# A change to a kernel

A Trainium2 kernel in Tile for eight cores. Each change is traced through the code before it is run; then its result is given, and at the end why.

## The inputs

From the reference program:

~~~python
D_MODEL = 1024
BATCH = 1
SEQ = 512
DEPTH = 2
GRID_W = 64
CTX_LEN = 256
Q_BLOCK = 128
EPS = 1e-6
ROPE_THETA = 10000.0
DA_HEADS = 4
DA_QK_DIM = 64
DA_V_DIM = 2 * DA_QK_DIM
DA_WIDTH = DA_HEADS * DA_V_DIM
GQ_HEADS = 8
GQ_KV_HEADS = 2
GQ_GROUP = GQ_HEADS // GQ_KV_HEADS
GQ_DIM = 128
GQ_WIDTH = GQ_HEADS * GQ_DIM
HY_WIDTH = 512
HY_ORDER = 2
HY_SHORT = 3
HY_EMB = 33
HY_BANDS = (HY_EMB - 1) // 2
HY_FFN = 64
HY_TARGET = 1e-2
HY_FAST_PCT = 0.3
HY_SLOW_PCT = 1.5
HY_MAX_DECAY = math.log(HY_TARGET) / HY_FAST_PCT
HY_MIN_DECAY = math.log(HY_TARGET) / HY_SLOW_PCT
HY_U = (HY_ORDER + 1) * HY_WIDTH
D_MIX = DA_WIDTH + GQ_WIDTH + HY_WIDTH
COL_SIZES = (DA_HEADS * 2 * DA_QK_DIM, DA_HEADS * 2 * DA_QK_DIM, DA_WIDTH, DA_WIDTH,
             GQ_WIDTH, GQ_KV_HEADS * GQ_DIM, GQ_KV_HEADS * GQ_DIM, GQ_WIDTH,
             HY_U, HY_WIDTH)
D_IN = sum(COL_SIZES)
kernel_name = 'hymba_style_diffattn_gqa_hyena_dit'
~~~

The reference program's inputs, by name, type and shape, before any split over the cores:

~~~text
x: bfloat16 [1, 512, 1024]
c: bfloat16 [1, 1024]
ctx: bfloat16 [1, 256, 1024]
c_ctx: bfloat16 [1024]
ada_w: bfloat16 [2, 1024, 3072]
ada_b: bfloat16 [2, 3072]
norm_g: bfloat16 [2, 1024]
w_in: bfloat16 [2, 1024, 6656]
w_out: bfloat16 [2, 2048, 1024]
da_lambda: bfloat16 [2, 4, 64]
da_subln_g: bfloat16 [2, 128]
gq_q_g: bfloat16 [2, 128]
gq_k_g: bfloat16 [2, 128]
gq_out_g: bfloat16 [2, 1024]
hy_short_w: bfloat16 [2, 3, 1536]
hy_short_b: bfloat16 [2, 1536]
hy_w1: bfloat16 [2, 33, 64]
hy_b1: bfloat16 [2, 64]
hy_w2: bfloat16 [2, 64, 64]
hy_b2: bfloat16 [2, 64]
hy_w3: bfloat16 [2, 64, 64]
hy_b3: bfloat16 [2, 64]
hy_w4: bfloat16 [2, 64, 1024]
hy_freq: bfloat16 [2, 64]
hy_bias: bfloat16 [2, 512]
hy_out_g: bfloat16 [2, 512]
final_g: bfloat16 [1024]
~~~

## The kernel

This version passes the check below. Parts that the changes do not touch are left out, as marked.

~~~python
import math
import numpy as np
import concourse.bass as bass
import concourse.tile as tile
from concourse import mybir
dt = mybir.dt
F32, BF, F16, F32R = dt.float32, dt.bfloat16, dt.float16, dt.float32r
AF = mybir.ActivationFunctionType
ALU = mybir.AluOpType
AX = mybir.AxisListType
PSUM = bass.MemoryType.PSUM
EPS = 1e-6
HYS = 64.0
GROUPS = [list(range(8))]
LX, LC = 512, 256
def input_shard_spec():
    c8 = ("core_a", "core_b", "hbm")
    return {
        "ada_w": (None, None, c8),
        "ada_b": (None, c8),
        "gq_out_g": (None, c8),
        "hy_bias": (None, c8),
        "hy_out_g": (None, c8),
    }
def _rope_tables(L, head_dim):
    rows = L // 64
    row = np.repeat(np.arange(rows), 64).astype(np.float32)
    col = np.tile(np.arange(64), rows).astype(np.float32)
    ad = head_dim // 2
    inv = (np.float32(10000.0) ** (-np.arange(0, ad, 2, dtype=np.float32) / np.float32(ad))).astype(np.float32)
    ar = row[:, None] * inv[None]
    ac = col[:, None] * inv[None]
    cos = np.concatenate([np.cos(ar), np.cos(ar), np.cos(ac), np.cos(ac)], 1)
    sin = np.concatenate([np.sin(ar), np.sin(ar), np.sin(ac), np.sin(ac)], 1)
    return cos.T.astype(np.float32), sin.T.astype(np.float32)
def _rot(head_dim):
    R = np.zeros((128, 128), np.float32)
    h = head_dim // 4
    for base in range(0, 128, 2 * h):
        for i in range(h):
            R[base + i + h, base + i] = -1.0
            R[base + i, base + i + h] = 1.0
    return R
# ... lines 44 to 54 stand in the diff
    f = np.linspace(1e-4, 15, 16, dtype=np.float32)[None]
    a = (f * w).astype(np.float32)
    return np.concatenate([t, np.cos(a), -np.sin(a)], -1).astype(np.float32).T
def _decay(L):
    t = np.linspace(0.0, 1.0, L, dtype=np.float32)[:, None]
    lo = math.log(1e-2) / 1.5
    hi = math.log(1e-2) / 0.3
    d = np.linspace(lo, hi, 512, dtype=np.float32)
    return np.exp(-t * np.abs(d)[None]).astype(np.float32)
def kernel(tc, ins, outs):
    nc = tc.nc
    V, S, T, G = nc.vector, nc.scalar, nc.tensor, nc.gpsimd
    out = outs[0]
    pid = nc.partition_id()
    half = pid % 2
    head = pid // 2
    grp = pid // 4
    def f32(ap):
        return ap.bitcast(F32)
# ... lines 74 to 81 stand in the diff
    d_cst = nc.inline_tensor(np.ascontiguousarray(cst), name="k_cst")
    d_id16 = nc.inline_tensor(ident.astype(np.float16), name="k_id16")
    d_idb = nc.inline_tensor(ident.astype(ml_dtypes.bfloat16), name="k_idb")
    d_rg = nc.inline_tensor(np.ascontiguousarray(np.stack([cosg, sing], 1)), name="k_rg")
# ... lines 86 to 92 stand in the diff
    with ExitStack() as es:
        P1 = es.enter_context(tc.tile_pool(name="one", bufs=1))
        P2 = es.enter_context(tc.tile_pool(name="two", bufs=2))
        P4 = es.enter_context(tc.tile_pool(name="four", bufs=4))
        PM = es.enter_context(tc.tile_pool(name="pm", bufs=4, space=PSUM))
        PS = es.enter_context(tc.tile_pool(name="ps2", bufs=2, space=PSUM))
        def mm(shape=(128, 512), d=F32, name="mm"):
            return PM.tile(list(shape), d, tag="mm", name=name)
        def s2(shape=(128, 1024), d=F32, name="s2"):
            return PS.tile(list(shape), d, tag="s2", name=name)
        stgs, R = [], {}
        def staging(name, items):
            n = 0
            for nm, cnt in items:
                R[nm] = (len(stgs), n)
                n += cnt
# ... lines 109 to 118 stand in the diff
            eng.dma_start(out=stgs[g][0][r:r + n, c0:c1], in_=src)
        def col(name, i=0, n=1, p=slice(0, 128)):
            g, r = R[name]
            return stgs[g][2][p, r + i:r + i + n]
        idb = P1.tile([128, 128], BF, name="idb")
        ld(nc.sync, "c", 8, ins["c"][:, :].rearrange("o (k p) -> (o k) p", p=128))
        ld(nc.scalar, "cc", 8, ins["c_ctx"][:].rearrange("(k p) -> k p", p=128))
        ld(nc.scalar, "ada_b", 6, ins["ada_b"][:, :].rearrange("l (j p) -> (l j) p", p=128))
        nc.sync.dma_start(out=idb[:], in_=d_idb[:, :])
        ld(nc.scalar, "norm_g", 16, ins["norm_g"][:, :].rearrange("l (j p) -> (l j) p", p=128))
        xin = [P1.tile([128, 2, 1024], BF, tag=t, name="xin_" + t) for t in ("hck", "PtG", "rd")]
        adw = [P1.tile([128, 8, 384], BF, tag="hxk", name="adw0")]
        nc.sync.dma_start(out=adw[0][:], in_=ins["ada_w"][0].rearrange("(k p) c -> p k c", p=128))
        nc.sync.dma_start(out=xin[0][:], in_=ins["ctx"][0].rearrange("(t p) c -> p t c", p=128))
        for i in range(2):
            nc.sync.dma_start(out=xin[1 + i][:], in_=ins["x"][0, 256 * i:256 * i + 256, :].rearrange("(t p) c -> p t c", p=128))
        cst_t = P1.tile([128, 384], F32R, name="cst")
        nc.scalar.dma_start(out=f32(cst_t[:]), in_=d_cst[:, :])
        identr, rotg, rotd = (cst_t[:, 128 * i:128 * i + 128] for i in range(3))
# ... lines 138 to 144 stand in the diff
        ld(nc.gpsimd, "sub_g", 2, ins["da_subln_g"][:, :])
        ld(nc.gpsimd, "final_g", 8, ins["final_g"][:].rearrange("(j p) -> j p", p=128))
        sw_ = ins["hy_short_w"][:, :, :].rearrange("l j c -> (l j) c")
        sb_ = ins["hy_short_b"][:, :]
        ld(nc.gpsimd, "wA", 6, sw_[:, bass.ds(pid * 64 + 512, 64)], 0, 64)
        ld(nc.gpsimd, "wA", 6, sw_[:, bass.ds(pid * 64, 64)], 64, 128)
        ld(nc.gpsimd, "wB", 6, sw_[:, bass.ds(pid * 64 + 1024, 64)], 0, 64)
        ld(nc.gpsimd, "bA", 2, sb_[:, bass.ds(pid * 64 + 512, 64)], 0, 64)
        ld(nc.gpsimd, "bA", 2, sb_[:, bass.ds(pid * 64, 64)], 64, 128)
        ld(nc.gpsimd, "bB", 2, sb_[:, bass.ds(pid * 64 + 1024, 64)], 0, 64)
        ld(nc.gpsimd, "ho_g", 2, ins["hy_out_g"][:, :], 64, 128)
        def const(name, val, d):
            t = P1.tile([128, 128], d, name=name)
            V.memset(f32(t[:]) if d == F32R else t[:], val)
            return t
# ... lines 160 to 167 stand in the diff
        def load_win(l, names):
            w = ins["w_in"][l].rearrange("(k p) c -> p k c", p=128)
            offs = {"kg": [grp * 128 + 3072], "qg": [pid * 128 + 2048], "gg": [pid * 128 + 3584],
                    "ka": [head * 128 + 512], "qa": [head * 128], "ga": [head * 128 + 1536],
                    "v": [grp * 128 + 3328, head * 128 + 1024],
                    "hA": [pid * 64 + 5120, pid * 64 + 4608], "hB": [pid * 64 + 5632, pid * 64 + 6144]}
            for nm in names:
                n = 256 if nm == "v" else 128
                pool = P2 if nm in ("kg", "ka", "v") else P1
                t = pool.tile([128, 8, n], BF, tag="w_" + nm, name=f"w_{nm}{l}")
                W[nm, l] = t
                o = offs[nm]
                step = n // len(o)
                for i, off in enumerate(o):
                    dsy(out=t[:, :, step * i:step * i + step], in_=w[:, :, bass.ds(off, step)])
        def load_wout(l):
            w = ins["w_out"][l]
            a = P1.tile([128, 8, 1024], BF, tag="wo_a", name=f"wo_a{l}")
            b = P1.tile([128, 8, 1024], BF, tag="wo_b", name=f"wo_b{l}")
            W["wo", l] = (b, a)
# ... lines 188 to 230 stand in the diff
            T.transpose(pt[:, 0:n], t[:, :], idb[0:n, 0:n])
            c = P1.tile([128, n], F32, name=f"cols{i}")
            V.tensor_copy(out=c[:], in_=pt[:, 0:n])
            stgs[i][2] = c
        to_cols(0)
        NLE = "natural_log_exp_and_others"
        S.preload_act_table_set(NLE)
        sth = P1.tile([128, 16], F32, name="sth")
        V.tensor_scalar(out=sth[:], in0=col("c", 0, 16), scalar1=-80.0, scalar2=None, op0=ALU.max)
        S.activation(sth[:], sth[:], AF.Exp, scale=-1.0)
        V.tensor_scalar(out=sth[:], in0=sth[:], scalar1=1.0, scalar2=None, op0=ALU.add)
        V.reciprocal(sth[:], sth[:])
        sil = P1.tile([128, 16], F32, name="sil")
        V.tensor_tensor(out=sil[:], in0=sth[:], in1=col("c", 0, 16), op=ALU.mult)
        silb = P1.tile([128, 2, 16], F16, name="silb")
        V.tensor_copy(out=silb[:, 0], in_=sil[:])
# ... lines 247 to 271 stand in the diff
        for g, tiles in ((0, [(0, 0), (0, 1)]), (1, [(1, 0), (1, 1), (2, 0), (2, 1)])):
# ... lines 273 to 285 stand in the diff
        for k in range(8):
            px = mm((128, 256), F32, "pxc")
            for t in range(2):
                T.matmul(px[:, 128 * t:128 * t + 128], lhsT=xn[0][:, t, 128 * k:128 * k + 128], rhs=identr, start=True, stop=True)
            if k % 2:
                V.tensor_scalar(out=hck[:, k], in0=px[:], scalar1=A1[:, k, 1:2], scalar2=SH[:, k, 1:2], op0=ALU.mult, op1=ALU.add)
            else:
                S.activation(hck[:, k], px[:], AF.Identity, scale=A1[:, k, 1:2], bias=SH[:, k, 1:2])
        for k in range(8):
            px = mm((128, 512), F32, "pxx")
            for t in range(4):
                T.matmul(px[:, 128 * t:128 * t + 128], lhsT=xn[1][:, t, 128 * k:128 * k + 128], rhs=identr, start=True, stop=True)
            if k % 2:
# ... lines 299 to 304 stand in the diff
        hg = P1.tile([128, 6], F32, name="hg")
        V.tensor_scalar(out=hg[:, 0:2], in0=col("go_g", 0, 2), scalar1=0.5, scalar2=None, op0=ALU.mult)
        for l in range(2):
            li = 0.8 - 0.6 * math.exp(-0.3 * l)
# ... lines 309 to 344 stand in the diff
            f, nat = (HCM if ctx else HXM)[l]
            w = 16 if ctx else 32
            def get(k):
                a = f(k)
                return a[:, :, bass.ds(half * w, w)] if qhalf else a
            return get
        def proj(w, get, n):
            p = mm((128, 512), F32, "pj")
            for k in range(8):
                T.matmul(p[:, 0:n], lhsT=w[:, k, :], rhs=get(k), start=(k == 0), stop=(k == 7))
            return p
        def gate_of(p, n, tag, pr=slice(0, 128)):
            th = P1.tile([128, 512], F32, tag="th", name="th")
            EPL["th"] = S.activation(th[pr, 0:n], p[pr, 0:n], AF.Tanh, scale=0.5)
            g = P1.tile([128, n], F16, tag=f"{tag}{n}", name=tag)
            V.scalar_tensor_tensor(out=g[pr], in0=th[pr, 0:n], scalar=1.0, in1=p[pr, 0:n], op0=ALU.add, op1=ALU.mult)
            return g, th
        def short_conv(l, p, nm, np_, n, ctx):
            wn, bn = ("wA", "bA") if nm == "hA" else ("wB", "bB")
            pr = slice(0, np_)
            taps = [col(wn, 3 * l + j, 1, pr) for j in range(3)]
            d = P1.tile([np_, n], F32, tag=f"c{nm}{n}", name=f"c{nm}")
            S.activation(d[:], p[pr, 0:n], AF.Identity, bias=col(bn, l, 1, pr), scale=taps[1])
            V.scalar_tensor_tensor(out=d[:, 1:n], in0=p[pr, 0:n - 1], scalar=taps[0], in1=d[:, 1:n], op0=ALU.mult, op1=ALU.add)
            V.scalar_tensor_tensor(out=d[:, 0:n - 1], in0=p[pr, 1:n], scalar=taps[2], in1=d[:, 0:n - 1], op0=ALU.mult, op1=ALU.add)
            return d
        def gates(l, ctx):
            n = LC if ctx else LX
            full, hq = mv(l, ctx), mv(l, ctx, True)
            p = proj(W["gg", l], full, n)
            gG, _ = gate_of(p, n, "gG")
            p = proj(W["ga", l], hq, n // 2)
            gA, _ = gate_of(p, n // 2, "gA")
            p = proj(W["hB", l], full, n)
            gH, th = gate_of(p, n, "gH", slice(64, 128))
            cB = short_conv(l, p, "hB", 64, n, ctx)
            p = proj(W["hA", l], full, n)
            cA = short_conv(l, p, "hA", 128, n, ctx)
            ut = P1.tile([64, n], F16, tag=f"ut{n}", name="ut")
            V.tensor_tensor(out=ut[:], in0=cA[0:64, :], in1=cB[:], op=ALU.mult)
            ST[l, ctx] = dict(gG=gG, gA=gA, gH=gH, cA=cA, ut=ut, n=n)
            return th
# ... lines 387 to 395 stand in the diff
            t = P1.tile([128, 512], F32, tag="lnt", name="lnt")
            n = int(np.prod(dst.shape[1:]))
            S.activation(t[:, 0:n], src, AF.Ln, bias=e[:, i:i + 1], scale=scale)
            S.activation(dst, t[:, 0:n], AF.Exp, scale=-0.5)
        def rope_to(qn, n, rot, cos, sin, dsts):
            pr_ = mm((128, 512), F32, "pr")
            T.matmul(pr_[:, 0:n], lhsT=rot, rhs=qn[:, 0:n], start=True, stop=True)
            t1 = P1.tile([128, 512], F32, tag="t1", name="t1")
            t2 = P1.tile([128, 512], F32, tag="t2", name="t2")
            sh = (lambda a: a) if len(cos.shape) == 2 else (lambda a: a.rearrange("p (r j) -> p r j", r=8))
            V.tensor_tensor(out=sh(t1[:, 0:n]), in0=sh(f32(qn[:, 0:n])), in1=cos, op=ALU.mult)
            V.tensor_tensor(out=sh(t2[:, 0:n]), in0=sh(pr_[:, 0:n]), in1=sin, op=ALU.mult)
            for d, sl in dsts:
                V.tensor_tensor(out=d, in0=t1[sl, 0:n], in1=t2[sl, 0:n], op=ALU.add)
        KV = {}
        def alloc_kv(l):
            KV[l] = (P2.tile([128, 768], F32R, tag="kgT", name=f"kgT{l}"),
                     P2.tile([128, 768], F32R, tag="kaT", name=f"kaT{l}"),
                     P2.tile([128, 6, 256], F16, tag="vsb", name=f"vsb{l}"))
        def keys(l, ctx):
            n = LC if ctx else LX
            b = 512 if ctx else 0
            kgT, kaT, vsb = KV[l]
# ... lines 419 to 425 left out
            rs = P1.tile([128, 512], F32, tag="rsk", name="rsk")
# ... lines 427 to 471 left out
        def queries_a(l, ctx):
            n = (LC if ctx else LX) // 2
            p = proj(W["qa", l], mv(l, ctx, True), n)
            if ctx:
                S.mul(q0[0:64, 256:384], p[0:64, 0:n], 0.125)
                S.mul(q1[64:128, 256:384], p[64:128, 0:n], 0.125)
            else:
                qn = P2.tile([128, 512], F32R, tag="qn", name="qna")
                S.mul(qn[:, 0:n], p[:, 0:n], 0.125)
                c, s = (rd[:, i].rearrange("p (r f) -> p r f", r=8)[:, :, bass.ds(half * 32, 32)] for i in range(2))
                rope_to(qn, n, rotd, c, s, [(q0[0:64, 0:256], slice(0, 64)), (q1[64:128, 0:256], slice(64, 128))])
        neglam = []
        def lambdas():
            lp = P1.tile([128, 2, 2, 64], F32, tag="th", name="lp")
            lv = lamb[:, :, :].rearrange("p (l i t) c -> p l i t c", l=2, i=2)
# ... lines 487 to 492 left out
            S.activation(le[:], ls[:], AF.Exp, bias=z[:])
            for l in range(2):
                li = 0.8 - 0.6 * math.exp(-0.3 * l)
                t = P1.tile([128, 1], F32, name=f"nlam{l}")
                V.tensor_tensor(out=t[:], in0=le[:, 2 * l + 1:2 * l + 2], in1=le[:, 2 * l:2 * l + 1], op=ALU.subtract)
                V.tensor_scalar(out=t[:], in0=t[:], scalar1=-li, scalar2=None, op0=ALU.add)
                neglam.append(t)
        HF = {}
# ... lines 501 to 518 stand in the diff
            pn = mm((128, 64), F32, "pn")
            for st in range(nt):
# ... lines 521 to 551 stand in the diff
        def exchange(recv, send):
            with tc.collective(replica_groups=GROUPS, shared_outs=[recv], sems=1) as cc:
                inc = cc.remote_dma_broadcast_einops(recv, send, remote_sem=cc.sems[0], rearrange="R p S f -> S p R f")
                cc.wait_inc(cc.sems[0], inc, acquire=[recv])
        def slabs(ctx):
            if ctx:
                s = P1.tile([128, 8, 144], F16, tag="snd_g", name="snd_c")
                r = P1.tile([128, 8, 144], F16, tag="rcv_g", name="rcv_c")
                return [(t[:, :, 0:64], t[:, :, 64:80], t[:, :, 80:144]) for t in (s, r)], (s, r)
            o = []
            for t in ("snd", "rcv"):
                o.append((P1.tile([128, 8, 128], F16, tag=t + "_h", name=t + "_h")[:], P1.tile([128, 8, 32], F16, tag=t + "_a", name=t + "_a")[:],
                          P1.tile([128, 8, 128], F16, tag=t + "_g", name=t + "_g")[:]))
# ... lines 565 to 567 left out
        def hyena(l, ctx, snd):
# ... lines 569 to 572 left out
            D = dc if ctx else dx
            H = HF[l, ctx]
# ... lines 575 to 577 left out
            us = P1.tile([128, 4, 64], F16, tag="us", name="us")
# ... lines 579 to 585 left out
            t1, t2 = tt[:, 0], tt[:, 1]
# ... lines 587 to 595 left out
            zh = P1.tile([128, 512], F32, tag="zh", name="zh")
# ... lines 597 to 635 left out
        def gq_attn(l, ctx, snd):
            st_ = ST[l, ctx]
            n, qT, sc = st_["n"], st_["qT"], st_["sclq"]
            kgT, _, vsb = KV[l]
# ... lines 640 to 656 left out
        def da_attn(l, ctx, snd):
            st_ = ST[l, ctx]
            n = st_["n"] // 2
            _, kaT, vsb = KV[l]
# ... lines 661 to 663 left out
            Pt = P1.tile([128, 6, 256], F16, tag="PtD", name="PtD")
            for t in range(n // 128):
                sl = slice(b0 + 128 * t, b0 + 128 * t + 128)
                Pa, ma = softmax_rows(q0[:, sl], kaT, c0, c1, None, "a")
                Pb, mb = softmax_rows(q1[:, sl], kaT, c0, c1, None, "b")
                V.tensor_tensor(out=mb[:, 1:2], in0=mb[:, 3:4], in1=neglam[l][:], op=ALU.mult)
                V.tensor_scalar(out=Pa[:, 0:nk], in0=Pa[:, 0:nk], scalar1=ma[:, 3:4], scalar2=None, op0=ALU.mult)
                V.scalar_tensor_tensor(out=Pa[:, 0:nk], in0=Pb[:, 0:nk], scalar=mb[:, 1:2], in1=Pa[:, 0:nk], op0=ALU.mult, op1=ALU.add)
                to_keys(Pa, Pt, t, nk)
            nj = nk // 128
            O = mm((128, 512), F32, "Oa")
            for j in range(nj):
                T.matmul(O[:, 0:n], lhsT=vsb[:, c0 // 128 + j, 128:256], rhs=Pt[:, j, 0:n], start=(j == 0), stop=(j == nj - 1))
            sq = P2.tile([128, 512], F32R, tag="sqk", name="sqd")
            S.activation(sq[:, 0:n], O[:, 0:n], AF.Square)
            pm_ = mm((128, 512), F32, "pmd")
# ... lines 680 to 686 stand in the diff
            pm_ = mm((128, 96), F32, "pst")
            for r in range(8):
                T.matmul(pm_[:, 0:w], lhsT=s1024[:], rhs=rcv[:, r, w:2 * w].bitcast(BF), start=(r == 0), stop=(r == 7))
            rs = P1.tile([128, 64], F32, tag="rst" + nm, name="rst")
            rsq(rs[:, 0:w], pm_[:, 0:w], i, scale)
            return rs
        def out_ha(l, ctx, rh, ra):
# ... lines 694 to 696 left out
            rs = rms_scale(rh, w, 2, "h", 2.0)
            mh = P1.tile([128, 4, 64], F16, tag="mh", name="mh")
            rv = rh.rearrange("p (i t) f -> p i t f", t=2)
            for t in range(2):
                pr = slice(64 * t, 64 * t + 64)
                V.tensor_tensor(out=mh[pr, :, 0:w], in0=rv[pr, :, t, 0:w], in1=rs[pr, 0:w].unsqueeze(1).to_broadcast([64, 4, w]), op=ALU.mult)
            py = mm((128, 8, w), F32, "pyr")
            for j in range(8):
                for i in range(4):
                    T.matmul(py[:, j], lhsT=b[:, 4 + i, 128 * j:128 * j + 128], rhs=mh[:, i, 0:w], start=(i == 0), stop=False)
                for h in range(4):
                    T.matmul(py[:, j], lhsT=b[:, h, 128 * j:128 * j + 128], rhs=ra[:, 2 * h:2 * h + 2, :], start=False, stop=(h == 3))
            t = P1.tile([128, 8, 64], F32, tag="yg", name="yg")
# ... lines 710 to 712 left out
        def out_g(l, ctx, rg_):
# ... lines 714 to 716 left out
            rs = rms_scale(rg_, w, 0, "g")
            gs = P1.tile([128, 8, 64], F32, tag="hxt", name="gs")
            V.tensor_tensor(out=gs[:, :, 0:w], in0=rs[:, 0:w].unsqueeze(1).to_broadcast([128, 8, w]),
                            in1=adall[l][2][:, :, int(ctx):int(ctx) + 1].to_broadcast([128, 8, w]), op=ALU.mult)
            t = P1.tile([128, 8, 64], F32, tag="yg", name="yg2")
# ... lines 722 to 729 left out
        def norm_own(ctx):
            w = 32 if ctx else 64
            xs = xT[:, :, 64:96] if ctx else xT[:, :, 0:64]
            sq = P1.tile([128, 8, 64], F32R, tag="zh", name="sqx")
# ... lines 734 to 739 left out
            rs = P1.tile([128, 64], F32, tag="rsx", name="rsx")
            rsq(rs[:, 0:w], pm_[:, 0:w])
            return xs, rs[:, 0:w].unsqueeze(1).to_broadcast([128, 8, w]), w
        def next_h(ctx):
            A1, SH, _ = adall[1]
            i = int(ctx)
            xs, rb, w = norm_own(ctx)
            t = P1.tile([128, 8, 64], F32, tag="hxt", name="hxt")
            V.tensor_tensor(out=t[:, :, 0:w], in0=xs, in1=A1[:, :, i:i + 1].to_broadcast([128, 8, w]), op=ALU.mult)
            V.tensor_tensor(out=t[:, :, 0:w], in0=t[:, :, 0:w], in1=rb, op=ALU.mult)
            hl = P1.tile([128, 8, w], F16, tag=f"hl{i}", name=f"hl{i}")
            V.tensor_tensor(out=hl[:], in0=t[:, :, 0:w], in1=SH[:, :, i:i + 1].to_broadcast([128, 8, w]), op=ALU.add)
            h = P1.tile([128, 8, 8, w], F16, tag="hc" if ctx else "wo_a", name=f"hall{i}")
            with tc.collective(replica_groups=GROUPS, shared_outs=[h[:]], sems=1) as cc:
                inc = cc.remote_dma_broadcast_einops(h[:].rearrange("p r k f -> p r (k f)"), hl[:].rearrange("p k f -> p (k f)"), remote_sem=cc.sems[0], repeat="R p f -> S p R f")
                cc.wait_inc(cc.sems[0], inc, acquire=[h[:]])
            nat = P1.tile([128, 8, 8 * w], F16, tag="hck" if ctx else "hxk", name=f"hnat{i}")
            for kk in range(2):
                V.tensor_copy(out=nat[:, 4 * kk:4 * kk + 4, :].rearrange("p k (r f) -> p k r f", r=8), in_=h[:].rearrange("p r k f -> p k r f")[:, 4 * kk:4 * kk + 4])
            (HCM if ctx else HXM)[1] = (lambda k: h[:, :, k, :], nat)
        xT = P1.tile([128, 8, 96], F32, name="xT")
        for kk in range(2):
            px = mm((128, 4, 96), BF, "px")
# ... lines 763 to 769 stand in the diff
        alloc_kv(0)
        keys(0, True)
        queries_g(0, True)
        queries_a(0, True)
        lambdas()
        make_filter(0, True)
        (sc, rc), (sct, rct) = slabs(True)
        gq_attn(0, True, sc[2])
        da_attn(0, True, sc[1])
        hyena(0, True, sc[0])
        exchange(rct[:], sct[:])
        keys(0, False)
        queries_g(0, False)
        queries_a(0, False)
        load_wout(0)
        make_filter(0, False)
        (sx, rx), _ = slabs(False)
        hyena(0, False, sx[0])
        exchange(rx[0], sx[0])
        da_attn(0, False, sx[1])
        exchange(rx[1], sx[1])
        out_ha(0, True, rc[0], rc[1])
        out_g(0, True, rc[2])
        next_h(True)
        load_win(1, ("kg", "ka", "v"))
        gq_attn(0, False, sx[2])
        exchange(rx[2], sx[2])
        load_win(1, ("gg", "ga", "hB", "hA", "qg", "qa"))
        out_ha(0, False, rx[0], rx[1])
        make_filter(1, False)
        out_g(0, False, rx[2])
        next_h(False)
        alloc_kv(1)
        keys(1, True)
        th = gates(1, False)
        phase(1, th)
        keys(1, False)
        queries_g(1, False)
        queries_a(1, False)
        load_wout(1)
# ... lines 810 to 818 left out
        xs, rb, w = norm_own(False)
        t = P1.tile([128, 8, 64], F32, tag="hxt", name="xft")
        V.tensor_tensor(out=t[:], in0=xs, in1=col("final_g", 0, 8).unsqueeze(2).to_broadcast([128, 8, 64]), op=ALU.mult)
        ob = P1.tile([128, 8, 64], BF, tag="hl0", name="ob")
        V.tensor_tensor(out=ob[:], in0=t[:], in1=rb, op=ALU.mult)
        pf = mm((64, 8, 128), BF, "pf")
        for k in range(8):
            T.transpose(pf[:, k, :], ob[:, k, :], idb[:, :])
        orow = P1.tile([64, 1024], BF, tag="yg", name="orow")
        V.tensor_copy(out=orow[:], in_=pf[:].rearrange("p k c -> p (k c)"))
        ev = P1.tile([64, 8, 1024], BF, tag="wo_b", name="ev")
        with tc.collective(replica_groups=GROUPS, shared_outs=[ev[:]], sems=1) as cc:
            inc = cc.remote_dma_broadcast_einops(ev[:], orow[:], remote_sem=cc.sems[0], repeat="R p f -> S p R f")
            cc.wait_inc(cc.sems[0], inc, acquire=[ev[:]])
        nc.sync.dma_start(out=out[0].rearrange("(r p) c -> p r c", p=64), in_=ev[:])
~~~

## The check

Each version is built for the chip and then run in the instruction-level simulator with its race detector on. The run must end, and the outputs must be finite and agree with the reference within bounds. A version can fail by a data race, a semaphore race, a deadlock, NaN or inf, wrong values, a read of memory that it has not written, or a refusal by the build. The simulator fills memory that was never written with NaN and refuses most reads of bytes that still belong to an earlier tile. Tile gives a tile its slot at its first write; tiles of one tag take their slots in the order in which the code first writes them, while other ready work may be reordered; a deadlock over slots is found when the kernel is built.

## Change 1, to the kernel above

~~~diff
--- before.py
+++ after.py
@@ -44,11 +44,12 @@
 def _dft(L):
     k = np.arange(L, dtype=np.float64)
     s = np.arange(L, dtype=np.float64)
-    ang = np.pi * np.mod((2 * s[:, None] + 1) * (2 * k[None] + 1), 8 * L) / (4 * L)
-    th = np.pi * (2 * k + 1) / (2 * L)
-    cw = np.cos(th / 2).reshape(L // 128, 128).T
-    sw = np.sin(th / 2).reshape(L // 128, 128).T
-    return np.cos(ang).astype(np.float16), np.sin(ang).astype(np.float16), cw.astype(np.float32), sw.astype(np.float32)
+    odd = 2 * k[None] + 1
+    ang = np.pi * np.mod((2 * s[:, None] + 1) * odd, 8 * L) / (4 * L)
+    an0 = np.pi * np.mod(s[:, None] * odd, 4 * L) / (2 * L)
+    def tab(f, a):
+        return f(a).astype(np.float16).reshape(L // 128, 128, L).transpose(1, 0, 2).reshape(128, -1)
+    return np.cos(ang).astype(np.float16), np.sin(ang).astype(np.float16), np.concatenate([tab(np.cos, an0), tab(np.sin, an0)], 1)
 def _zfeat(L):
     t = np.linspace(0.0, 1.0, L, dtype=np.float32)[:, None]
     w = (2.0 * math.pi * np.arange(L, dtype=np.float32)[:, None] / L).astype(np.float32)
@@ -74,8 +75,8 @@
     cosg, sing = _rope_tables(LX, 128)
     cosd1, sind1 = _rope_tables(LX, 64)
     cosd, sind = np.concatenate([cosd1, cosd1], 0), np.concatenate([sind1, sind1], 0)
-    C2x, S2x, cwx, swx = _dft(512)
-    C2c, S2c, cwc, swc = _dft(256)
+    C2x, S2x, Fx = _dft(512)
+    C2c, S2c, Fc = _dft(256)
     import ml_dtypes
     ident = np.eye(128, dtype=np.float32)
     cst = np.concatenate([ident, _rot(128), _rot(64)], 1)
@@ -86,7 +87,7 @@
     d_rd = nc.inline_tensor(np.ascontiguousarray(np.stack([cosd, sind], 1)), name="k_rd")
     d_dx = nc.inline_tensor(np.ascontiguousarray(np.stack([C2x, S2x], 0)), name="k_dx")
     d_dc = nc.inline_tensor(np.ascontiguousarray(np.stack([C2c, S2c], 0)), name="k_dc")
-    d_tw = nc.inline_tensor(np.ascontiguousarray(np.concatenate([cwx, swx, cwc, swc], 1)), name="k_tw")
+    d_f = nc.inline_tensor(np.ascontiguousarray(np.concatenate([Fx, Fc], 1)), name="k_f")
     d_z = nc.inline_tensor(np.ascontiguousarray(np.concatenate([_zfeat(512), _zfeat(256)], 1)), name="k_z")
     d_dec = nc.inline_tensor(np.ascontiguousarray(np.concatenate([_decay(512), _decay(256)], 0)), name="k_dec")
     from contextlib import ExitStack
@@ -109,10 +110,10 @@
             t = P1.tile([n, 128], BF, name=name)
             stgs.append([t, n, None])
             return t
-        stA = staging("stgA", (("c", 8), ("cc", 8), ("ada_b", 6), ("norm_g", 16)))
+        stA = staging("stgA", (("c", 8), ("cc", 8), ("ada_b", 6), ("norm_g", 16),
+                               ("b1", 1), ("b2", 1), ("b3", 1), ("fr", 1)))
         stB = staging("stgB", (("final_g", 8), ("q_g", 2), ("k_g", 2), ("go_g", 2), ("sub_g", 2),
-                               ("wA", 6), ("bA", 2), ("wB", 6), ("bB", 2), ("ho_g", 2),
-                               ("b1", 1), ("b2", 1), ("b3", 1), ("fr", 1)))
+                               ("wA", 6), ("bA", 2), ("wB", 6), ("bB", 2), ("ho_g", 2)))
         V.memset(stB[:], 0.0)
         def ld(eng, name, n, src, c0=0, c1=128):
             g, r = R[name]
@@ -138,7 +139,7 @@
         id16 = P1.tile([128, 128], F16, name="id16")
         nc.scalar.dma_start(out=id16[:], in_=d_id16[:, :])
         for nm, key in (("b1", "hy_b1"), ("b2", "hy_b2"), ("b3", "hy_b3"), ("fr", "hy_freq")):
-            ld(nc.gpsimd, nm, 1, ins[key][:, :].rearrange("(o l) i -> o (l i)", o=1))
+            ld(nc.scalar, nm, 1, ins[key][:, :].rearrange("(o l) i -> o (l i)", o=1))
         ld(nc.gpsimd, "q_g", 2, ins["gq_q_g"][:, :])
         ld(nc.gpsimd, "k_g", 2, ins["gq_k_g"][:, :])
         ld(nc.gpsimd, "go_g", 2, ins["gq_out_g"][:, :])
@@ -160,8 +161,8 @@
         o128 = const("o128", 1.0 / 128, F32R)
         o1024 = const("o1024", 1.0 / 1024, F32R)
         s1024 = const("s1024", 1.0 / 1024, BF)
-        eps3 = P1.tile([128, 3], F32, name="eps3")
-        for i, e in enumerate((EPS, EPS * 128, EPS / (HYS * HYS))):
+        eps3 = P1.tile([128, 5], F32, name="eps3")
+        for i, e in enumerate((EPS, EPS * 128, EPS / (HYS * HYS), EPS * LX * LX, EPS * LC * LC)):
             V.memset(eps3[:, i:i + 1], e)
         W = {}
         dsy = nc.sync.dma_start
@@ -188,43 +189,15 @@
             dsy(out=b[:, 0:4], in_=w[0:512, :].rearrange("(k p) c -> p k c", p=128))
             dsy(out=b[:, 4:8], in_=w[1536:2048, :].rearrange("(k p) c -> p k c", p=128))
             dsy(out=a[:], in_=w[512:1536, :].rearrange("(k p) c -> p k c", p=128))
-        adw.append([P1.tile([128, 8, 128], BF, tag=t, name="adw1" + t) for t in ("snd_h", "rcv_h", "snd_g")])
-        for j in range(3):
-            dsy(out=adw[1][j][:], in_=ins["ada_w"][1, :, 128 * j:128 * j + 128].rearrange("(k p) c -> p k c", p=128))
-        load_win(0, ("gg", "ga", "hB", "hA"))
-        zt = P2.tile([33, 768], F32, tag="vsb", name="zt")
-        dsy(out=zt[:], in_=d_z[:, :])
+        zt = P1.tile([33, 96], F32, name="zt")
+        dsy(out=zt[:, 0:64], in_=d_z[:, bass.ds(pid * 64, 64)])
+        dsy(out=zt[:, 64:96], in_=d_z[:, bass.ds(pid * 32 + 512, 32)])
         w1b = P1.tile([33, 2, 64], BF, name="w1b")
         dsy(out=w1b[:], in_=ins["hy_w1"][:, :, :].rearrange("l i j -> i l j"))
         w2b = P1.tile([128, 64], BF, name="w2b")
         dsy(out=w2b[:], in_=ins["hy_w2"][:, :, :].rearrange("l i j -> (l i) j"))
         w3b = P1.tile([128, 64], BF, name="w3b")
         dsy(out=w3b[:], in_=ins["hy_w3"][:, :, :].rearrange("l i j -> (l i) j"))
-        w4b = P1.tile([128, 2, 64], BF, name="w4b")
-        dsy(out=w4b[:], in_=ins["hy_w4"][:, :, :].rearrange("l i (d c) -> (l i) d c", d=2)[:, :, bass.ds(pid * 64, 64)])
-        dec = P1.tile([128, 6, 64], F32, name="dec")
-        dsy(out=dec[:], in_=d_dec[:, :].rearrange("(s p) c -> p s c", p=128)[:, :, bass.ds(pid * 64, 64)])
-        tw = P1.tile([128, 12], F32, name="tw")
-        dsy(out=tw[:], in_=d_tw[:, :])
-        skb = P1.tile([128, 2, 64], BF, name="skb")
-        dsy(out=skb[:], in_=ins["hy_bias"][:, :].rearrange("(o l) c -> o l c", o=1).to_broadcast([128, 2, 64]))
-        lamb = P1.tile([128, 8, 64], BF, tag="hl0", name="lamb")
-        dsy(out=lamb[:], in_=ins["da_lambda"][:, :, :].rearrange("(o l) i c -> o (l i) c", o=1).to_broadcast([128, 8, 64]))
-        load_win(0, ("kg", "qg"))
-        dx = P1.tile([128, 2, 4, 512], F16, name="dx")
-        for i in range(2):
-            dsy(out=dx[:, i], in_=d_dx[i].rearrange("(s p) f -> p s f", p=128))
-        dc = P1.tile([128, 2, 2, 256], F16, name="dc")
-        for i in range(2):
-            dsy(out=dc[:, i], in_=d_dc[i].rearrange("(s p) f -> p s f", p=128))
-        rg = P1.tile([128, 2, 512], F32, name="rg")
-        dsy(out=rg[:], in_=d_rg[:, :, :])
-        load_win(0, ("ka", "v", "qa"))
-        rd = P1.tile([128, 2, 512], F32, name="rd")
-        dsy(out=rd[:], in_=d_rd[:, :, :])
-        xr = P1.tile([96, 1024], BF, tag="hxt", name="xr")
-        dsy(out=xr[0:64, :], in_=ins["x"][0, bass.ds(pid * 64, 64), :])
-        dsy(out=xr[64:96, :], in_=ins["ctx"][0, bass.ds(pid * 32, 32), :])
         def to_cols(i):
             t, n, _ = stgs[i]
             pt = mm((128, 128), BF, "pt")
@@ -247,25 +220,59 @@
         V.tensor_tensor(out=silb[:, 1], in0=sil[:], in1=silb[:, 0], op=ALU.subtract)
         silv = silb[:, :, :].rearrange("p h (c k) -> p k h c", c=2)
         adall = {}
-        def ada(l):
+        def ada(l, pay=None):
             ap_ = mm((128, 3, 4), F32, "ap_")
             for j in range(3):
                 for k in range(8):
                     T.matmul(ap_[:, j, :].rearrange("p (h c) -> p h c", h=2), lhsT=adw[0][:, k, 128 * j:128 * j + 128] if l == 0 else adw[1][j][:, k], rhs=silv[:, k], start=(k == 0), stop=(k == 7))
             a1 = P1.tile([128, 3, 4], F32, name=f"a1_{l}")
             V.tensor_copy(out=a1[:], in_=ap_[:])
-            mine = P1.tile([128, 3, 2], F32, name=f"adm{l}")
-            V.tensor_tensor(out=mine[:], in0=a1[:, :, 0:2], in1=a1[:, :, 2:4], op=ALU.add)
-            V.scalar_tensor_tensor(out=mine[:], in0=mine[:], scalar=1.0, in1=col("ada_b", 3 * l, 3).unsqueeze(2).to_broadcast([128, 3, 2]), op0=ALU.mult, op1=ALU.add)
-            every = P1.tile([128, 8, 6], F32, name=f"ade{l}")
+            F = 6 if pay is None else 54
+            if pay is None:
+                pay = P1.tile([128, 6], F32, name=f"adm{l}")
+            mine = pay[:, 0:6].rearrange("p (j c) -> p j c", c=2)
+            V.tensor_tensor(out=mine, in0=a1[:, :, 0:2], in1=a1[:, :, 2:4], op=ALU.add)
+            V.scalar_tensor_tensor(out=mine, in0=mine, scalar=1.0, in1=col("ada_b", 3 * l, 3).unsqueeze(2).to_broadcast([128, 3, 2]), op0=ALU.mult, op1=ALU.add)
+            if l == 0:
+                adw.append([P1.tile([128, 8, 128], BF, tag=t, name="adw1" + t) for t in ("snd_h", "rcv_h", "snd_g")])
+                V.tensor_copy(out=adw[1][0][:, 0, 0:6], in_=pay[:, 0:6])
+            every = P1.tile([128, 8, F], F32, tag="yg" if l else "ade0", name=f"ade{l}")
             with tc.collective(replica_groups=GROUPS, shared_outs=[every[:]], sems=1) as cc:
-                inc = cc.remote_dma_broadcast_einops(every[:], mine[:].rearrange("p j c -> p (j c)"), remote_sem=cc.sems[0], repeat="R p f -> S p R f")
+                inc = cc.remote_dma_broadcast_einops(every[:], pay[:], remote_sem=cc.sems[0], repeat="R p f -> S p R f")
                 cc.wait_inc(cc.sems[0], inc, acquire=[every[:]])
-            av = every[:, :, :].rearrange("p r (j c) -> p (r j) c", c=2)
+            av = P1.tile([128, 24, 2], F32, name=f"av{l}")
+            V.tensor_copy(out=av[:].rearrange("p (r j) c -> p r (j c)", r=8), in_=every[:, :, 0:6])
             n1 = P1.tile([128, 8, 2], F32, name=f"n1_{l}")
             V.scalar_tensor_tensor(out=n1[:], in0=av[:, 8:16, :], scalar=1.0, in1=col("norm_g", 8 * l, 8).unsqueeze(2).to_broadcast([128, 8, 2]), op0=ALU.add, op1=ALU.mult)
             adall[l] = (n1, av[:, 0:8], av[:, 16:24])
+            return every
         ada(0)
+        for j in range(3):
+            dsy(out=adw[1][j][:], in_=ins["ada_w"][1, :, 128 * j:128 * j + 128].rearrange("(k p) c -> p k c", p=128))
+        load_win(0, ("gg", "ga", "hB", "hA"))
+        w4b = P1.tile([128, 2, 64], BF, name="w4b")
+        dsy(out=w4b[:], in_=ins["hy_w4"][:, :, :].rearrange("l i (d c) -> (l i) d c", d=2)[:, :, bass.ds(pid * 64, 64)])
+        dec = P1.tile([128, 6, 64], F32, name="dec")
+        dsy(out=dec[:], in_=d_dec[:, :].rearrange("(s p) c -> p s c", p=128)[:, :, bass.ds(pid * 64, 64)])
+        skb = P1.tile([128, 2, 64], BF, name="skb")
+        dsy(out=skb[:], in_=ins["hy_bias"][:, :].rearrange("(o l) c -> o l c", o=1).to_broadcast([128, 2, 64]))
+        lamb = P1.tile([128, 8, 64], BF, tag="hl0", name="lamb")
+        dsy(out=lamb[:], in_=ins["da_lambda"][:, :, :].rearrange("(o l) i c -> o (l i) c", o=1).to_broadcast([128, 8, 64]))
+        load_win(0, ("kg", "qg"))
+        dx = P1.tile([128, 2, 4, 512], F16, name="dx")
+        for i in range(2):
+            dsy(out=dx[:, i], in_=d_dx[i].rearrange("(s p) f -> p s f", p=128))
+        dc = P1.tile([128, 2, 2, 256], F16, name="dc")
+        for i in range(2):
+            dsy(out=dc[:, i], in_=d_dc[i].rearrange("(s p) f -> p s f", p=128))
+        rg = P1.tile([128, 2, 512], F32, name="rg")
+        dsy(out=rg[:], in_=d_rg[:, :, :])
+        load_win(0, ("ka", "v", "qa"))
+        rd = P1.tile([128, 2, 512], F32, name="rd")
+        dsy(out=rd[:], in_=d_rd[:, :, :])
+        xr = P1.tile([96, 1024], BF, tag="hxt", name="xr")
+        dsy(out=xr[0:64, :], in_=ins["x"][0, bass.ds(pid * 64, 64), :])
+        dsy(out=xr[64:96, :], in_=ins["ctx"][0, bass.ds(pid * 32, 32), :])
         hxk = P1.tile([128, 8, 512], F16, tag="hxk", name="hxk0")
         hck = P1.tile([128, 8, 256], F16, tag="hck", name="hck0")
         xn = {0: P1.tile([128, 2, 1024], F32R, tag="wo_b", name="xnc"), 1: P1.tile([128, 4, 1024], F32R, tag="wo_a", name="xnx")}
@@ -273,13 +280,19 @@
             nt = len(tiles)
             ss = P1.tile([128, nt], F32, name=f"ss{g}")
             for i, (a, b) in enumerate(tiles):
-                jk = P1.tile([128, 1024], BF, tag="rsk", name="junk")
-                S.activation(jk[:], xin[a][:, b], AF.Square, accum_out=ss[:, i:i + 1])
+                jk = P1.tile([128, 1024], BF, tag="rsk" if i % 2 else "th", name="junk")
+                if g and i % 2:
+                    V.scalar_tensor_tensor(out=jk[:], in0=xin[a][:, b], scalar=1.0, in1=xin[a][:, b], op0=ALU.mult, op1=ALU.mult, accum_out=ss[:, i:i + 1])
+                else:
+                    S.activation(jk[:], xin[a][:, b], AF.Square, accum_out=ss[:, i:i + 1])
             rs = P1.tile([128, nt], F32, name=f"rs0_{g}")
             S.activation(ss[:], ss[:], AF.Ln, scale=1.0 / 1024, bias=eps3[:, 0:1])
             last_exp = S.activation(rs[:], ss[:], AF.Exp, scale=-0.5)
             for i, (a, b) in enumerate(tiles):
-                V.tensor_scalar(out=xn[g][:, i], in0=xin[a][:, b], scalar1=rs[:, i:i + 1], scalar2=None, op0=ALU.mult)
+                if g and i == 3:
+                    S.activation(xn[g][:, i], xin[a][:, b], AF.Identity, scale=rs[:, i:i + 1])
+                else:
+                    V.tensor_scalar(out=xn[g][:, i], in0=xin[a][:, b], scalar1=rs[:, i:i + 1], scalar2=None, op0=ALU.mult)
         with tc.issue_after(last_exp.ins):
             S.preload_act_table_set("silu_and_others")
         A1, SH, _ = adall[0]
@@ -299,6 +312,8 @@
                 V.tensor_scalar(out=hxk[:, k], in0=px[:], scalar1=A1[:, k, 0:1], scalar2=SH[:, k, 0:1], op0=ALU.mult, op1=ALU.add)
             else:
                 S.activation(hxk[:, k], px[:], AF.Identity, scale=A1[:, k, 0:1], bias=SH[:, k, 0:1])
+        ftab = P1.tile([128, 5120], F16, tag="wo_a", name="ftab")
+        dsy(out=ftab[:], in_=d_f[:, :])
         HXM = {0: (lambda k: hxk[:, k, :].rearrange("p (r f) -> p r f", r=8), hxk)}
         HCM = {0: (lambda k: hck[:, k, :].rearrange("p (r f) -> p r f", r=8), hck)}
         to_cols(1)
@@ -309,36 +324,36 @@
             V.tensor_scalar(out=hg[:, 2 + l:3 + l], in0=col("sub_g", l), scalar1=0.5 * (1.0 - li), scalar2=None, op0=ALU.mult)
         V.tensor_scalar(out=hg[:, 4:6], in0=col("ho_g", 0, 2), scalar1=0.5, scalar2=None, op0=ALU.mult)
         w1f = P1.tile([33, 128], F32, tag="mh", name="w1f")
-        G.tensor_copy(out=w1f[:], in_=w1b[:].rearrange("p l j -> p (l j)"))
+        V.tensor_copy(out=w1f[:], in_=w1b[:].rearrange("p l j -> p (l j)"))
         wbd = []
         for i, wb in enumerate((w2b, w3b)):
             t = P1.tile([128, 128], F32, tag=("snd_a", "rcv_a")[i], name=f"wbd{i}")
             G.memset(t[:], 0.0)
             for l in range(2):
-                G.tensor_copy(out=t[64 * l:64 * l + 64, 64 * l:64 * l + 64], in_=wb[64 * l:64 * l + 64, :])
+                V.tensor_copy(out=t[64 * l:64 * l + 64, 64 * l:64 * l + 64], in_=wb[64 * l:64 * l + 64, :])
             wbd.append(t)
         MAGIC = 1.5 * 2.0 ** 23
-        h3 = P1.tile([128, 768], F16, name="h3")
+        pay = P1.tile([128, 54], F32, name="pay")
         hin = None
         for i in range(3):
-            a = P2.tile([128, 768], F32, tag="kgT", name="mlp_a")
-            kk = P2.tile([128, 768], F32, tag="kgT", name="mlp_k")
-            for b, e in ((0, 512), (512, 768)):
-                p = mm((128, 512), F32, "pmlp")
-                if i == 0:
-                    T.matmul(p[:, 0:e - b], lhsT=w1f[:], rhs=zt[:, b:e], start=True, stop=True)
-                else:
-                    T.matmul(p[:, 0:e - b], lhsT=wbd[i - 1][:], rhs=hin[:, b:e], start=True, stop=True)
-                V.tensor_scalar(out=a[:, b:e], in0=p[:, 0:e - b], scalar1=col(f"b{i + 1}"), scalar2=col("fr"), op0=ALU.add, op1=ALU.mult)
+            a = P1.tile([128, 96], F32, tag="mlpa", name=f"mlp_a{i}")
+            kk = P1.tile([128, 96], F32, tag="mlpk", name=f"mlp_k{i}")
+            p = mm((128, 96), F32, "pmlp")
+            T.matmul(p[:], lhsT=(w1f if i == 0 else wbd[i - 1])[:], rhs=(zt if i == 0 else hin)[:], start=True, stop=True)
+            V.tensor_scalar(out=a[:], in0=p[:], scalar1=col(f"b{i + 1}"), scalar2=col("fr"), op0=ALU.add, op1=ALU.mult)
             V.tensor_scalar(out=kk[:], in0=a[:], scalar1=1.0 / (2 * math.pi), scalar2=MAGIC, op0=ALU.mult, op1=ALU.add)
             V.tensor_scalar(out=kk[:], in0=kk[:], scalar1=MAGIC, scalar2=-2 * math.pi, op0=ALU.subtract, op1=ALU.mult)
             V.tensor_tensor(out=a[:], in0=a[:], in1=kk[:], op=ALU.add)
             V.tensor_scalar(out=a[:], in0=a[:], scalar1=3.1415925, scalar2=-3.1415925, op0=ALU.min, op1=ALU.max)
             if i < 2:
-                hin = P2.tile([128, 768], F32, tag="kaT", name="mlp_h")
+                hin = P1.tile([128, 96], F32, tag="mlph", name=f"mlp_h{i}")
                 S.activation(hin[:], a[:], AF.Sin)
             else:
-                S.activation(h3[:], a[:], AF.Sin)
+                S.activation(pay[:, 6:54].bitcast(F16), a[:], AF.Sin)
+        evp = ada(1, pay)
+        h3 = P1.tile([128, 768], F16, name="h3")
+        for b, e, o in ((0, 64, 0), (64, 96, 512)):
+            V.tensor_copy(out=h3[:, o:o + 8 * (e - b)].rearrange("p (r f) -> p r f", r=8), in_=evp[:, :, 6:54].bitcast(F16)[:, :, b:e])
         EPL = {}
         ST = {}
         def mv(l, ctx, qhalf=False):
@@ -387,9 +402,9 @@
         def phase(l, th):
             with tc.issue_after(EPL["th"].ins):
                 S.preload_act_table_set(NLE)
-            e = P1.tile([128, 3], F32, name=f"epl{l}")
-            V.scalar_tensor_tensor(out=e[64:128], in0=th[64:128, 0:3], scalar=0.0, in1=eps3[64:128], op0=ALU.mult, op1=ALU.add)
-            V.scalar_tensor_tensor(out=e[0:64], in0=th[64:128, 0:3], scalar=0.0, in1=eps3[0:64], op0=ALU.mult, op1=ALU.add)
+            e = P1.tile([128, 5], F32, name=f"epl{l}")
+            V.scalar_tensor_tensor(out=e[64:128], in0=th[64:128, 0:5], scalar=0.0, in1=eps3[64:128], op0=ALU.mult, op1=ALU.add)
+            V.scalar_tensor_tensor(out=e[0:64], in0=th[64:128, 0:5], scalar=0.0, in1=eps3[0:64], op0=ALU.mult, op1=ALU.add)
             EPL["e"] = e
         def rsq(dst, src, i=0, scale=1.0):
             e = EPL["e"]
@@ -501,18 +516,16 @@
         def make_filter(l, ctx):
             nt = 2 if ctx else 4
             p0 = 512 if ctx else 0
-            D = dc if ctx else dx
-            two = 8 if ctx else 0
-            cw = tw[:, two:two + nt].unsqueeze(2).to_broadcast([128, nt, 64])
-            sw = tw[:, two + nt:two + 2 * nt].unsqueeze(2).to_broadcast([128, nt, 64])
+            L = 128 * nt
+            o = 4096 if ctx else 0
+            F = ftab[:, o:o + 2 * nt * L].rearrange("p (i s f) -> p i s f", i=2, s=nt)
             ph = mm((128, nt, 2, 64), F32, "ph")
             for st in range(nt):
                 T.matmul(ph[:, st], lhsT=h3[64 * l:64 * l + 64, p0 + 128 * st:p0 + 128 * st + 128], rhs=w4b[64 * l:64 * l + 64], start=True, stop=True)
             hf = P1.tile([128, 4, 2, 64], F32, tag="t1", name="hf")
             hf = hf[:, 0:nt]
             so = 4 if ctx else 0
-            for dd in range(2):
-                V.tensor_tensor(out=hf[:, :, dd], in0=ph[:, :, dd], in1=dec[:, so:so + nt], op=ALU.mult)
+            V.tensor_tensor(out=hf, in0=ph[:], in1=dec[:, so:so + nt].unsqueeze(2).to_broadcast([128, nt, 2, 64]), op=ALU.mult)
             V.memset(hf[0:1, 0, 1, :], 0.0)
             sq = P2.tile([128, 4, 2, 64], F32R, tag="sqk", name="hfsq")
             S.activation(sq[:, 0:nt], hf, AF.Square)
@@ -521,31 +534,19 @@
                 for dd in range(2):
                     T.matmul(pn[:], lhsT=o1024[:], rhs=sq[:, st, dd], start=(st == 0 and dd == 0), stop=(st == nt - 1 and dd == 1))
             rq = P1.tile([128, 64], F32, tag="hfrs", name="hfrs")
-            rsq(rq[:], pn[:], 0, 1024.0)
-            ad = P1.tile([128, 4, 2, 64], F16, tag="us", name="hfad")
-            G.tensor_tensor(out=ad[:, 0:nt, 0], in0=hf[:, :, 0], in1=hf[:, :, 1], op=ALU.add)
-            G.tensor_tensor(out=ad[:, 0:nt, 1], in0=hf[:, :, 0], in1=hf[:, :, 1], op=ALU.subtract)
-            ps = []
+            rsq(rq[:], pn[:], 4 if ctx else 3, 1024.0 * L * L)
+            V.tensor_tensor(out=hf, in0=hf, in1=rq[:].unsqueeze(1).unsqueeze(1).to_broadcast([128, nt, 2, 64]), op=ALU.mult)
+            ad = P1.tile([128, 2, 4, 64], F16, tag="us", name="hfad")
+            V.tensor_tensor(out=ad[:, 0, 0:nt], in0=hf[:, :, 0], in1=hf[:, :, 1], op=ALU.add)
+            V.tensor_tensor(out=ad[:, 1, 0:nt], in0=hf[:, :, 0], in1=hf[:, :, 1], op=ALU.subtract)
+            H = P1.tile([128, 2, nt, 64], F32, tag=f"H{l}{int(ctx)}", name=f"H{l}{int(ctx)}")
+            p = mm((128, 2, nt, 64), F32, "pH")
             for i in range(2):
-                p = mm((128, nt, 2, 64), F32, "pH")
                 for ft in range(nt):
                     for st in range(nt):
-                        T.matmul(p[:, ft], lhsT=D[:, i, st, 128 * ft:128 * ft + 128], rhs=ad[:, st], start=(st == 0), stop=(st == nt - 1))
-                ps.append(p)
-            pc, pss = ps
-            H = P1.tile([128, 2, nt, 64], F32, tag=f"H{l}{int(ctx)}", name=f"H{l}{int(ctx)}")
-            t = P1.tile([128, 2, 4, 64], F32, tag="t2", name="hft")
-            V.tensor_tensor(out=H[:, 0], in0=pc[:, :, 0], in1=cw, op=ALU.mult)
-            V.tensor_tensor(out=t[:, 0, 0:nt], in0=pss[:, :, 0], in1=sw, op=ALU.mult)
-            V.tensor_tensor(out=H[:, 1], in0=pss[:, :, 1], in1=cw, op=ALU.mult)
-            V.tensor_tensor(out=t[:, 1, 0:nt], in0=pc[:, :, 1], in1=sw, op=ALU.mult)
-            G.tensor_tensor(out=H[:, 0], in0=H[:, 0], in1=t[:, 0, 0:nt], op=ALU.add)
-            G.tensor_tensor(out=H[:, 1], in0=H[:, 1], in1=t[:, 1, 0:nt], op=ALU.subtract)
-            rb = rq[:].unsqueeze(1).to_broadcast([128, nt, 64])
-            G.tensor_tensor(out=H[:, 0], in0=H[:, 0], in1=rb, op=ALU.mult)
-            G.tensor_tensor(out=H[:, 1], in0=H[:, 1], in1=rb, op=ALU.mult)
-            G.tensor_tensor(out=H[:, 0], in0=H[:, 0], in1=skb[:, l].unsqueeze(1).to_broadcast([128, nt, 64]), op=ALU.add)
-            V.tensor_scalar(out=H[:], in0=H[:], scalar1=1.0 / (128 * nt), scalar2=None, op0=ALU.mult)
+                        T.matmul(p[:, i, ft], lhsT=F[:, i, st, 128 * ft:128 * ft + 128], rhs=ad[:, i, st], start=(st == 0), stop=(st == nt - 1))
+            V.scalar_tensor_tensor(out=H[:, 0], in0=skb[:, l].unsqueeze(1).to_broadcast([128, nt, 64]), scalar=1.0 / L, in1=p[:, 0], op0=ALU.mult, op1=ALU.add)
+            S.copy(H[:, 1], p[:, 1])
             HF[l, ctx] = H
         Y = P1.tile([128, 2, 4, 128], F16, name="Y")
         G.memset(Y[:], 0.0)
@@ -680,7 +681,7 @@
             T.matmul(pm_[:, 0:n], lhsT=o128[:], rhs=sq[:, 0:n], start=True, stop=True)
             rs = P1.tile([128, 512], F32, tag="rsk", name="rsd")
             rsq(rs[:, 0:n], pm_[:, 0:n])
-            oa = P1.tile([128, 256], F32, tag="oa", name="oa")
+            oa = P1.tile([128, 256], F32, tag="zh", name="oa")
             V.tensor_tensor(out=oa[:, 0:n], in0=O[:, 0:n], in1=rs[:, 0:n], op=ALU.mult)
             V.scalar_tensor_tensor(out=snd, in0=dv(oa[:, 0:n]), scalar=hg[:, 2 + l:3 + l], in1=dv(st_["gA"][:]), op0=ALU.mult, op1=ALU.mult)
         def rms_scale(rcv, w, i, nm, scale=1.0):
@@ -763,7 +764,6 @@
             for k in range(4):
                 T.transpose(px[:, k, :], xr[:, 128 * (4 * kk + k):128 * (4 * kk + k) + 128], idb[0:96, 0:96])
             V.tensor_copy(out=xT[:, 4 * kk:4 * kk + 4, :], in_=px[:])
-        ada(1)
         th = gates(0, True)
         th = gates(0, False)
         phase(0, th)
~~~

### Trace

Step 1. Hunks in order.
- `_dft` returns a packed F16 table; Fx is [128, 4096], Fc is [128, 1024]. `d_tw` becomes `d_f`, 5120 columns.
- Staging: b1, b2, b3 and fr move from stgB to stgA, loaded on `nc.scalar`.
- `eps3` grows to five columns; so does `e` in `phase`.
- The load block shrinks: `zt` is [33, 96] per core, `tw` goes, and the other loads move below `ada(0)`.
- `ada` takes `pay`; `every` has 6 or 54 columns, tags "ade0" and "yg"; `av` is a new copy. The adw1 tiles are made inside `ada(0)`.
- `junk` alternates tags rsk and th; some squares move to V, one normalisation to S.
- New `ftab`, tag "wo_a", filled by one DMA.
- The MLP runs on 96 columns per core, and h3 is rebuilt from the collective of `ada(1, pay)`.
- `make_filter` multiplies directly by `ftab`.
- `oa` takes tag "zh"; the late `ada(1)` goes.

Step 2. Staging. stgA now has 8+8+6+16+4 = 42 rows, and b1 lies at row 38. Each new row is `rearrange("(o l) i -> o (l i)", o=1)`, 128 values, so a tile without a memset is still fully written. The loads stand before `to_cols(0)`, so the bytes have a writer. stgB has 34 rows and keeps `V.memset(stB[:], 0.0)`. Closed.

Step 3. Filter scale. pn holds sum/1024. `rsq(rq[:], pn[:], 4 if ctx else 3, 1024.0 * L * L)` forms L²·sum + bias, with bias EPS·LX² at index 3 and EPS·LC² at index 4. The power -1/2 gives 1/(L·sqrt(sum+EPS)), and the skip term is scaled by 1.0/L. The old code multiplied everything by `1.0 / (128 * nt)`. These agree.

Step 4. Twiddle removal. The old H[:,0] is cos(ang)·cos(th/2) + sin(ang)·sin(th/2) = cos(ang − th/2) on the sum h0+h1. ang = π(2s+1)(2k+1)/(4L) and th/2 = π(2k+1)/(4L), so the difference is πs(2k+1)/(2L), which is `an0`. H[:,1] is sin(ang − th/2) on h0−h1. The modulus 4L over 2L is a full 2π. `ad[:, i]` carries sum, then difference, matching F[:, 0] and F[:, 1]. The view offset 4096 for ctx with 2·2·256 = 1024 columns ends at 5120. Correct.

Step 5. PSUM width of `pH`: for x, 2·4·64 = 512 fp32, one bank; each (i, ft) column group runs start to stop before the next begins. The PSUM page of the Trainium skill says a new first matmul clears the bits but not the data, so finished groups survive. `S.copy(H[:, 1], p[:, 1])` and the V read take one PSUM operand each.

Step 6. Payload. `pay[:, 6:54].bitcast(F16)` is 96 halves and `a` is [128, 96]. `pay[:, 0:6]` is written in `ada(1, pay)` before the broadcast. On receipt, `[:, :, 0:64]` goes to h3 columns 0..511 in rank order, matching `zt` at pid*64, and 64:96 to 512..767. Row content follows. The "yg" slot has no earlier tenant, and 1728 bytes fit its 2048.

Step 7. adw1. `V.tensor_copy(out=adw[1][0][:, 0, 0:6], in_=pay[:, 0:6])` writes finite values that the later DMA covers; Tile orders the two writes. Does `ada(1)` read them unwritten? All three DMAs stand before it. No fault.

Step 8. Tags th and zh. `junk` is 1024 BF = 2048 bytes, equal to th; its life ends inside the loop. `oa` is 1024 bytes in zh's 2048 and is consumed in `da_attn`. `e` reads `th[64:128, 0:5]`, inside the written columns. Nothing there.

Step 9. Tag "wo_a", one slot in P1. Tenants in code order of first write: `xnx`, then `ftab`, then `a` of `load_wout(0)`, then `hall0` of `next_h(False)`, then `a` of `load_wout(1)`. Accessors of `ftab`: its DMA, then the pH matmuls of `make_filter(0, True)`, `make_filter(0, False)` and `make_filter(1, False)`. Do they all come before `a` takes the slot? The main sequence reads:

`load_wout(0)`
`make_filter(0, False)`
...
`out_g(0, True, rc[2])`
`next_h(True)`
...
`make_filter(1, False)`
`out_g(0, False, rx[2])`

Two of the three readers stand after `load_wout(0)`. The slot of `ftab` is released only after its last accessor, so `dsy(out=a[:], ...)` must wait for the pH matmuls of `make_filter(1, False)`.

Step 10. Is that delay only slow, or a cycle? With `make_filter(0, False)` alone, `a` would merely arrive late: the filter needs h3, w4b, dec, ftab and freed slots. For `make_filter(1, False)` the first PSUM tile is `ph`, tag "mm". Tiles of that tag are first written in code order, so `ph` comes after every mm tile of `out_g(0, True)` and `next_h(True)`.

Those need `a`. It holds w_out rows 512:1536, the 1024 grouped-query rows, and `out_ha` reads only `b`. The body of `out_g` that unpacks the weights is left out, but `W["wo", l] = (b, a)` leaves it as the only consumer for `rg_`. If its product is an mm tile, its first matmul waits on the DMA of `a`, and `ph` stands behind it.

Step 11. Does the cycle survive if that product used the other PSUM pool? `next_h(True)` calls `norm_own(True)`, which squares xT's ctx columns after layer 0's output is added, then `rsq(rs[:, 0:w], pm_[:, 0:w])`. The allocation of `pm_` is left out; its siblings of that name are mm tiles. That chain also depends on `a`. Either route gives: `a` waits for `ftab` released; release waits for `make_filter(1, False)`; its `ph` waits for an earlier mm tile; that tile waits for `a`. Four mm buffers do not help, since the order of first writes is what binds.

Reordering cannot help either: other ready work may move, but not across the first-write order of one tag. The old code had no such edge, since `make_filter` read `D` (dx, dc), each with its own tag.

Step 12. Remaining: `dc` and `dx` are still loaded for `hyena`. The V square with `accum_out` writes SBUF fp32. No space growth of note, since `ftab`'s 10240 bytes lie within wo_a's 16384.

Step 13. Weighing. The arithmetic, payload and staging hold. The `ftab` lifetime across `load_wout(0)` makes a slot cycle on every schedule, and a deadlock over slots is found when the kernel is built. The forecast is a deadlock at build; the left-out body of `out_g` is the only uncertainty.

Verdict before the run: it deadlocks (chance of passing: 5 in 100).

### Result

The version deadlocked.

~~~text
concourse.bass_interp.DeadlockException: Deadlock detected!
Tile wo_a0_999 (needed by I-1003, InstDMACopy from kernel.py::191) is waiting for a slot of tag 'wo_a' of pool 'one' (bufs=1); all of that tag's slots are held by ftab_389.
Tile wo_b1_2039 (needed by I-2040, InstDMACopy from kernel.py::189) is waiting for a slot of tag 'wo_b' of pool 'one' (bufs=1); all of that tag's slots are held by wo_b0_1000.
If the tiles on a line above must be live at the same time, raise bufs= for their tag or give some of them another tag.
Core 0, ins I-1321, InstMatmult from kernel.py::728 deadlocked waiting for instruction I-1003, InstDMACopy from kernel.py::191 to complete in instruction I-1321
Core 0, ins I-1322, InstMatmult from kernel.py::728 deadlocked waiting for instruction I-1003, InstDMACopy from kernel.py::191 to complete in instruction I-1322
Core 0, ins I-1322, InstMatmult from kernel.py::728 deadlocked waiting for instruction I-1321, InstMatmult from kernel.py::728 to start in instruction I-1322
Core 0, ins I-1323, InstMatmult from kernel.py::728 deadlocked waiting for instruction I-1322, InstMatmult from kernel.py::728 to start in instruction I-1323
Core 0, ins I-1326, InstMatmult from kernel.py::728 deadlocked waiting for instruction I-1003, InstDMACopy from /
~~~

## Trying a fix

Steps 9 to 11 found this: ftab_389 holds the one slot of 'wo_a' that wo_a0_999 needs, so I-1003 waits, and matmuls I-1321 to I-1323, likely of out_g, wait for it. The repair must place every reader of ftab before load_wout(0). The last line is cut.

~~~diff
--- before.py
+++ after.py
@@ -782,6 +782,7 @@
         queries_g(0, False)
         queries_a(0, False)
+        make_filter(0, False)
+        make_filter(1, False)
         load_wout(0)
-        make_filter(0, False)
         (sx, rx), _ = slabs(False)
         hyena(0, False, sx[0])
@@ -797,5 +798,4 @@
         load_win(1, ("gg", "ga", "hB", "hA", "qg", "qa"))
         out_ha(0, False, rx[0], rx[1])
-        make_filter(1, False)
         out_g(0, False, rx[2])
         next_h(False)
~~~

All three filters now read ftab before wo_a0 is written, and none needs w_out or layer 0's output, so the cycle is gone. The filter for layer 1 keeps its result under its own H tag, its temporaries are released in order, and EPL["e"] is still that of phase(0). No tile is added, so space is unchanged. The remaining risk is a second fault hidden by the deadlock, such as a race or the smaller fp16 filter values. Chance of passing: 88 in 100.

The patched version passed the check.

The run confirms that the build now orders the program and that its outputs agree with the reference; the patched version was not run on a chip. It cures the fault and keeps the whole change. It gives up the place of `make_filter(1, False)` between `out_ha(0, False, rx[0], rx[1])` and `out_g(0, False, rx[2])`. "The repair must place every reader" is too strong: a tag of its own for `ftab`, space allowing, would also break the cycle. A reader that stands after `load_wout(0)` but waits for nothing that needs `a` only delays the DMA of `a`, as step 10 says of `make_filter(0, False)`.

## Why change 1 failed

The deciding rule is the one stated under "The check": a tile gets its slot at its first write, and tiles of one tag are first written in code order, so a reader that stands behind the next tenant's consumers can close a cycle. Before the change, the two late calls, both with ctx False, read `dx`, which has a tag of its own.

On a chip. The build stops while the instructions are being ordered, so no program exists and nothing reaches a chip.

The trace in hindsight. Step 1 overstates one point that does not bear on the verdict: of the loads, those of `w1b`, `w2b` and `w3b` stay above `ada(0)`. Step 12 says that the V square writes SBUF fp32; that is true only of its accumulator output in `ss`, for its main output `jk` is BF. This does not bear on the verdict either. Step 9 decided the case and holds; steps 10 and 11 gave the closing link.

Step 10 inferred that the left-out body of `out_g` consumes `a`. The result bears that out: the matmuls that wait for the DMA into `wo_a0` stand at line 728 of the changed file, which by the diff's hunk headers is line 727 of the kernel above, among the left-out lines of `out_g`. That the product is an mm tile, and that step 11's `pm_` is one, stays likely, since neither allocation is printed. The pass of the patched version fits both and proves neither.

Recounts agree: 42 and 34 staging rows, 512 fp32 for `pH`, 1728 bytes of payload, 10240 bytes of `ftab` in 16384. The patched version showed no second fault.

To carry over. When a new table is put into a one-slot tag that later tiles reuse, list every reader of the table in code order and see whether any stands after the first write of the next tenant. If one does, check whether anything that this reader must wait for, an earlier tile of a shared tag included, needs the next tenant.
